# A change to a kernel

A Trainium2 kernel in Tile. Each change is traced through the code before it is run; then its result is given, and at the end why.

## The inputs

From the reference program:

~~~python
D_MODEL = 1024
BATCH = 1
SEQ = 256
DEPTH = 2
N_MIXERS = 3
GDN_DK = 128
GDN_DV = 128
GDN_HEADS = D_MODEL // GDN_DK
GDN_CONV = 4
GDN_CHUNK = 64
GDN_QK = GDN_HEADS * GDN_DK
GDN_V = GDN_HEADS * GDN_DV
GDN_IN = 2 * GDN_QK + 2 * GDN_V + 2 * GDN_HEADS
MOBA_DH = 128
MOBA_HEADS = D_MODEL // MOBA_DH
MOBA_BLOCK = 256
MOBA_TOPK = 3
MOBA_QBLOCK = 16
ROPE_THETA = 500000.0
ROPE_DIMS = MOBA_DH // 4
RET_DK = 256
RET_DV = 512
RET_HEADS = D_MODEL // RET_DK
RET_CHUNK = 128
XPOS_BASE = 10000.0
D_FF = ((8 * D_MODEL + 3 * 256 - 1) // (3 * 256)) * 256
DEEPNORM_ALPHA = (2 * DEPTH) ** 0.25
DEEPNORM_BETA = (8 * DEPTH) ** -0.25
LN_EPS = 1e-5
NORM_EPS = 1e-6
NEG_INF = -1e30
F32 = jnp.float32
kernel_name = 'hybrid_gdn_moba_retention_deepnorm'
_drawn_inputs = setup_inputs
def setup_inputs(seed: int = 0) -> dict:
    key = jax.random.key(seed)
    ks = jax.random.split(key, 24)
    n_a = len(range(0, DEPTH, N_MIXERS))
    n_b = len(range(1, DEPTH, N_MIXERS))
    n_c = len(range(2, DEPTH, N_MIXERS))
    def dense(k, shape, fan_in, gain=1.0):
        return jax.random.normal(k, shape, F32) * (gain * fan_in ** -0.5)
    def gain(k, shape):
        return 1.0 + 0.02 * jax.random.normal(k, shape, F32)
    x = jax.random.normal(ks[0], (BATCH, SEQ, D_MODEL), F32)
    a_w_in = dense(ks[1], (n_a, D_MODEL, GDN_IN), D_MODEL)
    a_conv = dense(ks[2], (n_a, GDN_CONV, 2 * GDN_QK + GDN_V), GDN_CONV)
    a_a_log = jnp.log(jax.random.uniform(ks[3], (n_a, GDN_HEADS), F32, 1.0, 16.0))
    dt = jnp.exp(jax.random.uniform(ks[4], (n_a, GDN_HEADS), F32, math.log(1e-3), math.log(1e-1)))
    a_dt_bias = dt + jnp.log(-jnp.expm1(-dt))
    a_norm_g = gain(ks[5], (n_a, GDN_DV))
    a_w_out = dense(ks[6], (n_a, GDN_V, D_MODEL), GDN_V, DEEPNORM_BETA)
    b_w_qkv = dense(ks[7], (n_b, D_MODEL, 3 * MOBA_HEADS * MOBA_DH), D_MODEL)
    b_w_out = dense(ks[8], (n_b, MOBA_HEADS * MOBA_DH, D_MODEL), MOBA_HEADS * MOBA_DH, DEEPNORM_BETA)
    c_w_in = dense(ks[9], (n_c, D_MODEL, 2 * RET_HEADS * RET_DK + 2 * RET_HEADS * RET_DV), D_MODEL)
    c_gn_g = gain(ks[10], (n_c, RET_HEADS * RET_DV))
    c_w_out = dense(ks[11], (n_c, RET_HEADS * RET_DV, D_MODEL), RET_HEADS * RET_DV, DEEPNORM_BETA)
    f_w13 = dense(ks[12], (DEPTH, D_MODEL, 2 * D_FF), D_MODEL)
    f_w2 = dense(ks[13], (DEPTH, D_FF, D_MODEL), D_FF, DEEPNORM_BETA)
    ln1_g = gain(ks[14], (DEPTH, D_MODEL))
    ln1_b = 0.02 * jax.random.normal(ks[15], (DEPTH, D_MODEL), F32)
    ln2_g = gain(ks[16], (DEPTH, D_MODEL))
    ln2_b = 0.02 * jax.random.normal(ks[17], (DEPTH, D_MODEL), F32)
    return {'x': x, 'a_w_in': a_w_in, 'a_conv': a_conv, 'a_a_log': a_a_log, 'a_dt_bias': a_dt_bias,
            'a_norm_g': a_norm_g, 'a_w_out': a_w_out, 'b_w_qkv': b_w_qkv, 'b_w_out': b_w_out,
            'c_w_in': c_w_in, 'c_gn_g': c_gn_g, 'c_w_out': c_w_out, 'f_w13': f_w13, 'f_w2': f_w2,
            'ln1_g': ln1_g, 'ln1_b': ln1_b, 'ln2_g': ln2_g, 'ln2_b': ln2_b}
def setup_inputs(seed=0):
    import zlib
    import numpy as np
    out = dict(_drawn_inputs(seed))
    spreads = {}
    factors = {'a_norm_g': 21.988}
    for name, (base, spread) in spreads.items():
        noise = np.random.default_rng([zlib.crc32(name.encode()), seed]).standard_normal(out[name].shape)
        drawn = base * np.exp(spread * noise) if base else spread * noise
        out[name] = jnp.asarray(drawn.astype(out[name].dtype))
    for name, factor in factors.items():
        out[name] = (out[name] * factor).astype(out[name].dtype)
    return out
~~~

## The kernel

This version passes the check below.

~~~python
import math
from contextlib import ExitStack
import numpy as np
import concourse.bass as bass
import concourse.tile as tile
from concourse import mybir
from concourse._compat import with_exitstack
F32 = mybir.dt.float32
F32R = mybir.dt.float32r
AF = mybir.ActivationFunctionType
OP = mybir.AluOpType
AX = mybir.AxisListType
P = 128
D = 1024
SEQ = 256
NT = SEQ // P
KT = D // P
H = 8
HC = 2 * H
DFF = 2816
NFF = DFF // P
ALPHA = 4.0 ** 0.25
SCALE = 128.0 ** -0.5
NEG = -1e30
WCOLS = 2048
NB8 = 9
DEBUG = True
NT2 = 6
NRAW = 3
NHL = 4
NPIECE = 4
NCHUNK = 102
LN_W0 = 2
LN_W1 = 1
@with_exitstack
def trunk_kernel(ctx: ExitStack, tc: tile.TileContext, xT, xtok, wst, wgate, conv, alog, dtb,
                 normg, lnp, lnpT, rope, out):
    nc = tc.nc
    cst = ctx.enter_context(tc.tile_pool(name="cst", bufs=1))
    wp = ctx.enter_context(tc.tile_pool(name="wp", bufs=1))
    big = ctx.enter_context(tc.tile_pool(name="big", bufs=1))
    wk = ctx.enter_context(tc.tile_pool(name="wk", bufs=2))
    psum = ctx.enter_context(tc.tile_pool(name="psum", bufs=1, space=bass.MemoryType.PSUM))
    dram = ctx.enter_context(tc.tile_pool(name="dram", bufs=1, space=bass.MemoryType.DRAM))
    ctx.enter_context(tc.manual_schedule())
    def b8(name, shape, dtype=F32):
        return big.tile(shape, dtype, tag="b8", name=name, bufs=NB8)
    def t2(name, shape=(P, 512)):
        return wk.tile(list(shape), F32, tag="t2", name=name, bufs=NT2)
    def bank(tag, name):
        return psum.tile([P, 512], F32, tag=tag, name=name, bufs=4)
    def quad(tag, name):
        return bank(tag, name).rearrange("p (a b) -> p a b", a=4)
    def act(out_, in_, func=AF.Copy, **kw):
        nc.scalar.activation(out_, in_, func, **kw)
    def tt(out_, a, b, op):
        nc.vector.tensor_tensor(out_, a, b, op=op)
    def stt(out_, a, s, b, op0, op1, **kw):
        nc.vector.scalar_tensor_tensor(out_, a, s, b, op0=op0, op1=op1, **kw)
    def split(hi, lo, src):
        act(hi, src)
        tt(lo, src, hi.bitcast(F32), OP.subtract)
    class Stream:
        def __init__(self):
            self.raw, self.hi, self.lo = {}, {}, {}
            self.loaded = self.piece = self.freed = 0
        def load(self):
            i = self.loaded
            self.loaded += 1
            self.raw[i] = wp.tile([P, WCOLS], F32, tag="raw", name=f"raw{i}", bufs=NRAW)
            n = 4 if i < 1 else 1
            w = WCOLS // n
            for s in range(n):
                nc.sync.dma_start(self.raw[i][:, s * w:(s + 1) * w], wst[i, :, s * w:(s + 1) * w])
        def step(self, n):
            while n:
                i, s = divmod(self.piece, NPIECE)
                if i >= NCHUNK or i >= self.freed + NHL:
                    return
                while self.loaded < NCHUNK and self.loaded <= i:
                    self.load()
                if s == 0:
                    self.hi[i] = wp.tile([P, WCOLS], F32R, tag="hi", name=f"hi{i}", bufs=NHL)
                    self.lo[i] = wp.tile([P, WCOLS], F32R, tag="lo", name=f"lo{i}", bufs=NHL)
                w = WCOLS // NPIECE
                c = slice(s * w, (s + 1) * w)
                split(self.hi[i][:, c], self.lo[i][:, c], self.raw[i][:, c])
                self.piece += 1
                n -= 1
                if s == NPIECE - 1:
                    del self.raw[i]
                    while self.loaded < NCHUNK and self.loaded <= i + NRAW:
                        self.load()
        def get(self, i):
            while self.piece < (i + 1) * NPIECE:
                assert i < self.freed + NHL, (i, self.freed)
                self.step(1)
            return self.hi[i], self.lo[i]
        def free(self, n=1):
            for _ in range(n):
                del self.hi[self.freed], self.lo[self.freed]
                self.freed += 1
    ws = Stream()
    threads = []
    def spawn(gen, wait=0):
        threads.append([gen, wait])
    ticks = [0]
    def DBG(*a):
        if DEBUG:
            print(ticks[0], *a)
    def tick():
        ticks[0] += 1
        ws.step(2)
        for t in list(threads):
            t[1] -= 1
            while t[1] <= 0:
                try:
                    t[1] += next(t[0])
                except StopIteration:
                    threads.remove(t)
                    break
    done = set()
    def until(*names):
        n = 0
        while not done.issuperset(names):
            tick()
            n += 1
        if n:
            DBG(f"until {names}: {n} idle ticks")
    def drain():
        while threads:
            tick()
    def proj_w(ps, chunk, f, nf):
        w = nf * P
        hi, lo = (c.rearrange("p (k c) -> p k c", c=w) for c in chunk)
        c = slice(f * P, (f + 1) * P)
        n = 0
        for k in range(KT):
            for a, b in ((hi, xTh), (hi, xTl), (lo, xTh)):
                nc.tensor.matmul(ps, a[:, k, c], b[:, k], start=(n == 0), stop=(n == 3 * KT - 1))
                n += 1
            if k % 4 == 3:
                tick()
    def proj_x(ps, chunks, t):
        ts = slice(t * P, (t + 1) * P)
        n = 0
        for j, ch in enumerate(chunks):
            hi, lo = (c.rearrange("p (k c) -> p k c", c=512) for c in ch)
            for k in range(4):
                for a, b in ((xTh, hi), (xTl, hi), (xTh, lo)):
                    nc.tensor.matmul(ps, a[:, 4 * j + k, ts], b[:, k], start=(n == 0), stop=(n == 3 * KT - 1))
                    n += 1
                if k % 2 == 1:
                    tick()
    def acc_out(acc, ot, chunk, k, t, first, last):
        ts = slice(t * P, (t + 1) * P)
        hi, lo = (c.rearrange("p (k c) -> p k c", c=D) for c in chunk)
        oh, ol = ot
        for n in range(2):
            c = slice(n * 512, (n + 1) * 512)
            nc.tensor.matmul(acc[t][n], oh[:, ts], hi[:, k, c], start=first, stop=False)
            nc.tensor.matmul(acc[t][n], ol[:, ts], hi[:, k, c], start=False, stop=False)
            nc.tensor.matmul(acc[t][n], oh[:, ts], lo[:, k, c], start=False, stop=last)
        tick()
    def layer_norm(t, acc, hres, gb, hnew, yy, row, outp=None):
        y = yy[:, t]
        mv = wk.tile([P, 8], F32, tag="lnmv", name=f"lnmv{row}{t}", bufs=4)
        st = wk.tile([P, 2, 6], F32, tag="lnst", name=f"lnst{row}{t}", bufs=2)
        for n in range(2):
            c = slice(n * 512, (n + 1) * 512)
            stt(y[:, c], hres[:, t, c], ALPHA, acc[t][n], OP.mult, OP.add)
            nc.vector.bn_stats(st[:, n], y[:, c])
        nc.vector.bn_aggr(mv[:, 0:2], st)
        nc.vector.tensor_scalar(mv[:, 2:3], mv[:, 1:2], 1e-5, None, op0=OP.add)
        nc.gpsimd.tensor_tensor(mv[:, 3:4], mv[:, 2:3], nhalf[:, 0:1], op=OP.pow)
        stt(mv[:, 4:5], mv[:, 0:1], -1.0, mv[:, 3:4], OP.mult, OP.mult)
        if outp is not None:
            for n in range(2):
                c = slice(n * 512, (n + 1) * 512)
                act(y[:, c], y[:, c], AF.Identity, scale=mv[:, 3:4], bias=mv[:, 4:5])
                tt(y[:, c], y[:, c], gb[:, 0, c], OP.mult)
                tt(hnew[:, t, c], y[:, c], gb[:, 1, c], OP.add)
                nc.sync.dma_start(outp[t * P:(t + 1) * P, c], hnew[:, t, c])
            return
        ts = slice(t * P, (t + 1) * P)
        yield LN_W0
        for n in range(2):
            c = slice(n * 512, (n + 1) * 512)
            act(y[:, c], y[:, c], AF.Identity, scale=mv[:, 3:4], bias=mv[:, 4:5])
        yield LN_W1
        for n in range(2):
            ps = quad("P", f"lnT{row}{t}{n}")
            for j in range(4):
                nc.tensor.transpose(ps[:, j], y[:, n * 512 + j * P:n * 512 + (j + 1) * P], ident)
            xf = t2(f"lnx{row}{t}{n}").rearrange("p (a b) -> p a b", a=4)
            for j in range(4):
                k = 4 * n + j
                g, b = gbT[:, row, 0, k:k + 1], gbT[:, row, 1, k:k + 1]
                if j % 2:
                    act(xf[:, j], ps[:, j], AF.Identity, scale=g, bias=b)
                else:
                    nc.vector.tensor_scalar(xf[:, j], ps[:, j], g, b, op0=OP.mult, op1=OP.add)
            split(xTh[:, 4 * n:4 * n + 4, ts], xTl[:, 4 * n:4 * n + 4, ts], xf)
        done.add(("x", row, t))
        nc.gpsimd.tensor_tensor(hnew[:, t], y, gb[:, 0], op=OP.mult)
        nc.gpsimd.tensor_tensor(hnew[:, t], hnew[:, t], gb[:, 1], op=OP.add)
    def load_gb(row):
        gb = b8(f"gb{row}", [P, 2, D])
        nc.scalar.dma_start(gb.rearrange("p a b -> p (a b)"),
                            bass.AP(tensor=lnp.tensor, offset=lnp.offset + 2 * row * D, ap=[[0, P], [1, 2 * D]]))
        return gb
    def new_acc(name):
        return [[bank("A", f"{name}{t}{n}") for n in range(2)] for t in range(2)]
    ws.load()
    xraw = b8("xraw", [P, KT, SEQ])
    for s in range(4):
        nc.scalar.dma_start(xraw[:, 2 * s:2 * s + 2], xT[:, 2 * s:2 * s + 2])
    wg = cst.tile([P, KT, 16], F32, name="wg")
    nc.scalar.dma_start(wg, wgate)
    cw = cst.tile([P, 24, 4], F32, name="cw")
    nc.scalar.dma_start(cw, conv)
    al = cst.tile([P, 2, H], F32, name="al")
    nc.scalar.dma_start(al[:, 0], bass.AP(tensor=alog.tensor, offset=alog.offset, ap=[[0, P], [1, H]]))
    nc.scalar.dma_start(al[:, 1], bass.AP(tensor=dtb.tensor, offset=dtb.offset, ap=[[0, P], [1, H]]))
    ng = cst.tile([P, 1], F32, name="ng")
    nc.scalar.dma_start(ng, normg)
    rp = cst.tile([32, 2, SEQ], F32, name="rp")
    nc.scalar.dma_start(rp, rope)
    gbT = cst.tile([P, 4, 2, KT], F32, name="gbT")
    nc.scalar.dma_start(gbT, lnpT)
    ones = cst.tile([P, P], F32, name="ones")
    nc.gpsimd.memset(ones, 1.0)
    ident = cst.tile([P, P], F32, name="ident")
    nc.gpsimd.affine_select(ident, ones, pattern=[[-1, P]], compare_op=OP.is_equal, fill=0.0, base=0,
                            channel_multiplier=1)
    upper = cst.tile([P, P], F32, name="upper")
    nc.gpsimd.affine_select(upper, ones, pattern=[[1, P]], compare_op=OP.is_ge, fill=0.0, base=0,
                            channel_multiplier=-1)
    cmask = cst.tile([P, 2 * P], F32, name="cmask")
    nc.gpsimd.memset(cmask, 0.0)
    nc.gpsimd.affine_select(cmask[:, P:], cmask[:, P:], pattern=[[-1, P]], compare_op=OP.is_ge, fill=NEG,
                            base=0, channel_multiplier=1)
    m16T = cst.tile([P, P], F32, name="m16T")
    nc.gpsimd.memset(m16T, 0.0)
    for b in range(4):
        nc.gpsimd.memset(m16T[32 * b:32 * b + 16, 32 * b + 16:32 * b + 32], 1.0)
    mask16 = cst.tile([P, P], F32, name="mask16")
    phalf = cst.tile([P, HC], F32, name="phalf")
    nc.gpsimd.memset(phalf, 0.5)
    nhalf = cst.tile([P, HC], F32, name="nhalf")
    nc.gpsimd.memset(nhalf, -0.5)
    xTh = big.tile([P, KT, SEQ], F32R, tag="xTh", name="xTh", bufs=1)
    xTl = big.tile([P, KT, SEQ], F32R, tag="xTl", name="xTl", bufs=1)
    for s in range(4):
        split(xTh[:, 2 * s:2 * s + 2], xTl[:, 2 * s:2 * s + 2], xraw[:, 2 * s:2 * s + 2])
        ws.step(1)
    stage = cst.tile([P, 2, H, 2], F32, name="stage")
    beta, gc = stage[:, 0], stage[:, 1]
    e2 = cst.tile([P, H, 2], F32, name="e2")
    e2f = e2.rearrange("p h c -> p (h c)")
    bB = cst.tile([P, 16], F32, name="bB")
    big_t = {}
    X = b8("X", [P, HC, P])
    V = b8("V", [P, HC, P])
    xB = cst.tile([P, 16, 16], F32, name="xB")
    def gates():
        pg = bank("A", "pgate")
        for k in range(KT):
            nc.tensor.matmul(pg[:16, :SEQ], wg[:, k], xraw[:, k], start=(k == 0), stop=(k == KT - 1))
        gsb = cst.tile([16, SEQ], F32, name="gsb")
        nc.vector.tensor_copy(gsb, pg[:16, :SEQ])
        yield 1
        pg2 = bank("A", "pgate2")
        for c in range(2):
            nc.tensor.transpose(pg2[:, 16 * c:16 * c + 16], gsb[:, c * P:(c + 1) * P], ident[:16, :16])
        nc.tensor.transpose(pg2[:, 128:256], m16T, ident)
        nc.vector.tensor_copy(mask16, pg2[:, 128:256])
        ba = cst.tile([P, 2, H, 2], F32, name="ba")
        nc.vector.tensor_copy(ba, pg2[:, :32].rearrange("p (c s h) -> p s h c", c=2, s=2))
        gt = cst.tile([P, 5, H, 2], F32, name="gt")
        act(gt[:, 0], ba[:, 0], AF.Exp, scale=-1.0)
        xa = gt[:, 1]
        tt(xa, ba[:, 1], al[:, 1, :, None].to_broadcast([P, H, 2]), OP.add)
        act(gt[:, 2], xa, AF.Abs)
        act(gt[:, 2], gt[:, 2], AF.Exp, scale=-1.0)
        ea = cst.tile([P, H], F32, name="ea")
        act(ea, al[:, 0], AF.Exp)
        nc.vector.tensor_scalar(gt[:, 0], gt[:, 0], 1.0, None, op0=OP.add)
        nc.vector.reciprocal(beta, gt[:, 0])
        nc.vector.tensor_scalar(gt[:, 3], gt[:, 2], 2.0, None, op0=OP.add)
        nc.vector.reciprocal(gt[:, 3], gt[:, 3])
        tt(gt[:, 2], gt[:, 2], gt[:, 3], OP.mult)
        tt(gt[:, 3], gt[:, 2], gt[:, 2], OP.mult)
        nc.vector.tensor_scalar(gt[:, 4], gt[:, 3], 1.0 / 15, 1.0 / 13, op0=OP.mult, op1=OP.add)
        for m in (11, 9, 7, 5, 3, 1):
            tt(gt[:, 4], gt[:, 4], gt[:, 3], OP.mult)
            nc.vector.tensor_scalar(gt[:, 4], gt[:, 4], 1.0 / m, None, op0=OP.add)
        stt(gt[:, 4], gt[:, 4], 2.0, gt[:, 2], OP.mult, OP.mult)
        stt(gt[:, 4], xa, 0.0, gt[:, 4], OP.max, OP.add)
        gg = cst.tile([P, H, 2], F32, name="gg")
        stt(gg, gt[:, 4], -1.0, ea[:, :, None].to_broadcast([P, H, 2]), OP.mult, OP.mult)
        yield 3
        ggf = gg.rearrange("p h c -> p (h c)")
        pc = bank("A", "pcum")
        nc.tensor.matmul(pc[:, 0:16], upper, ggf, start=True, stop=True)
        nc.tensor.matmul(pc[:, 16:32], ones, ggf, start=True, stop=True)
        nc.vector.tensor_copy(gc, pc[:, 0:16].rearrange("p (h c) -> p h c", c=2))
        tt(e2, pc[:, 16:32].rearrange("p (h c) -> p h c", c=2), gc, OP.subtract)
        act(e2, e2, AF.Exp)
        done.add("e2")
        yield 1
        pst = bank("A", "pstage")
        nc.tensor.transpose(pst[:32, :P], stage.rearrange("p a h c -> p (a h c)"), ident)
        stT = cst.tile([32, P], F32, name="stT")
        nc.vector.tensor_copy(stT, pst[:32, :P])
        d1 = dram.tile([32, P], F32, name="d1")
        nc.gpsimd.dma_start(d1, stT)
        grow = big_t["grow"] = b8("grow", [P, HC, P])
        nc.gpsimd.dma_start(grow.rearrange("p a b -> p (a b)"),
                            bass.AP(tensor=d1.tensor, offset=d1.offset + 16 * P, ap=[[0, P], [1, HC * P]]))
        for b in range(8):
            nc.gpsimd.dma_start(bB[16 * b:16 * b + 16], bass.AP(tensor=d1.tensor, offset=d1.offset + 16 * b,
                                                               ap=[[P, 16], [1, 16]]))
        dT = big_t["dT"] = b8("dT", [P, HC, P])
        gcb = gc.rearrange("p h c -> p (h c)")[:, :, None]
        nc.gpsimd.tensor_tensor(dT, grow, gcb.to_broadcast([P, HC, P]), op=OP.subtract)
        nc.gpsimd.affine_select(dT, dT, pattern=[[0, HC], [1, P]], compare_op=OP.is_ge, fill=NEG, base=0,
                                channel_multiplier=-1)
        yield 5
        act(dT, dT, AF.Exp)
        act(grow, grow, AF.Exp)
        done.add("decay")
        for t in (X, V, xB):
            nc.gpsimd.memset(t, 0.0)
    def conv_silu(dst, ps, ft0, name):
        y = t2(f"cy{name}", (P, 2, SEQ))
        for f in range(2):
            act(y[:, f], ps[:, f], AF.Copy, scale=cw[:, ft0 + f, 3:4])
        for f in range(2):
            w = cw[:, ft0 + f]
            for s in (1, 2, 3):
                stt(y[:, f, s:], ps[:, f, :SEQ - s], w[:, 3 - s:4 - s], y[:, f, s:], OP.mult, OP.add)
        act(dst, y, AF.Silu)
    def to_tokens(src, name):
        ps = quad("A", f"pt{name}")
        for i in range(4):
            nc.tensor.transpose(ps[:, i], src[:, i // 2, (i % 2) * P:(i % 2 + 1) * P], ident)
        return ps
    def sumsq(ps, ss, j, name):
        for i in range(4):
            sq = wk.tile([P, P], F32, tag="sq", name=f"sq{name}{i}")
            act(sq, ps[:, i], AF.Square, accum_out=ss[:, 4 * j + i:4 * j + i + 1])
    kT = b8("kT", [P, H, SEQ])
    ssk = cst.tile([P, HC], F32, name="ssk")
    ssq = cst.tile([P, HC], F32, name="ssq")
    nk = cst.tile([P, HC], F32, name="nk")
    eq = cst.tile([P, HC], F32, name="eq")
    kd0 = cst.tile([P, H, P], F32, name="kd0")
    dG = dram.tile([8, HC, 16, 16], F32, name="dG")
    def keys(j, ps):
        conv_silu(kT[:, 2 * j:2 * j + 2], ps, 8 + 2 * j, f"k{j}")
        yield 4
        while "e2" not in done:
            yield 1
        pt = to_tokens(kT[:, 2 * j:2 * j + 2], f"k{j}")
        sumsq(pt, ssk, j, f"k{j}")
        for i in range(2):
            act(kd0[:, 2 * j + i], pt[:, 2 * i], scale=e2f[:, 4 * j + 2 * i:4 * j + 2 * i + 1])
        while "decay" not in done:
            yield 1
        if j == 0:
            big_t["gdT"] = b8("gdT", [P, HC, P])
        pg = quad("A", f"gram{j}")
        for i in range(4):
            kc = kT[:, 2 * j + i // 2, (i % 2) * P:(i % 2 + 1) * P]
            nc.tensor.matmul(pg[:, i], kc, kc, start=True, stop=True)
        gdT = big_t["gdT"]
        tt(gdT[:, 4 * j:4 * j + 4], pg, big_t["dT"][:, 4 * j:4 * j + 4], OP.mult)
        if j == 3:
            for b in range(8):
                q = nc.gpsimd if b % 2 else nc.sync
                q.dma_start(dG[b].rearrange("a j i -> j a i"), gdT[16 * b:16 * b + 16, :, 16 * b:16 * b + 16])
            spawn(inverse(), 5)
    def inverse():
        DBG("inverse")
        gdT = big_t["gdT"]
        nc.vector.tensor_scalar(nk, ssk, 1e-6, None, op0=OP.add)
        nc.gpsimd.tensor_tensor(nk, nk, phalf, op=OP.pow)
        done.add("nk")
        gB = cst.tile([P, 16, 16], F32, name="gB")
        nc.sync.dma_start(gB.rearrange("p a b -> p (a b)"),
                          bass.AP(tensor=dG.tensor, offset=dG.offset, ap=[[256, P], [1, 256]]))
        yield 3
        xBT = cst.tile([P, 16, 16], F32, name="xBT")
        cB = cst.tile([P, 2, 16], F32, name="cB")
        diag = gB.rearrange("p a b -> p (a b)")[:, 0:256:17]
        nc.vector.tensor_scalar(cB[:, 0], diag, 1e-6, None, op0=OP.add)
        nc.vector.reciprocal(cB[:, 0], cB[:, 0])
        tt(cB[:, 0], cB[:, 0], bB, OP.mult)
        nc.vector.tensor_scalar(cB[:, 1], cB[:, 0], -1.0, None, op0=OP.mult)
        tt(gB, gB, cB[:, 1, None, :].to_broadcast([P, 16, 16]), OP.mult)
        nc.vector.tensor_copy(xB.rearrange("p a b -> p (a b)")[:, 0:256:17], cB[:, 0])
        tB = cst.tile([P, 256], F32, name="tB")
        for i in range(1, 16):
            t3 = tB[:, :i * i].rearrange("p (a b) -> p a b", a=i)
            tt(t3, xB[:, :i, :i].rearrange("p j c -> p c j"), gB[:, None, :i, i].to_broadcast([P, i, i]), OP.mult)
            nc.vector.tensor_reduce(xB[:, i, :i], t3, axis=AX.X, op=OP.add)
            if i % 4 == 3:
                yield 1
        nc.vector.tensor_copy(xBT, xB.rearrange("p a b -> p b a"))
        yield 1
        dX = dram.tile([8, HC, 16, 16], F32, name="dX")
        dXT = dram.tile([8, HC, 16, 16], F32, name="dXT")
        for q, d, s in ((nc.sync, dX, xB), (nc.gpsimd, dXT, xBT)):
            q.dma_start(bass.AP(tensor=d.tensor, offset=d.offset, ap=[[256, P], [1, 256]]),
                        s.rearrange("p a b -> p (a b)"))
        yield 2
        for q, d, dst in ((nc.sync, dX, X), (nc.gpsimd, dXT, V)):
            for b in range(8):
                r = slice(16 * b, 16 * b + 16)
                q.dma_start(dst[r, :, r], d[b].rearrange("a i c -> i a c"))
        yield 4
        DBG("doubling")
        for lv in (16, 32, 64):
            ys = {}
            for j in range(4):
                s = slice(4 * j, 4 * j + 4)
                py = mm4("A", f"py{lv}{j}", gdT[:, s], X[:, s])
                ys[j] = t2(f"ys{lv}{j}", (P, 4, P))
                if lv == 16:
                    tt(ys[j], py, mask16[:, None, :].to_broadcast([P, 4, P]), OP.mult)
                else:
                    act(ys[j], py)
                if j % 2:
                    yield 1
            for j in range(4):
                s = slice(4 * j, 4 * j + 4)
                if lv == 64:
                    pz = mm4("A", f"pz{lv}{j}", ys[j], V[:, s])
                    act(V[0:64, s, 64:128], pz[0:64, :, 64:128], scale=-1.0)
                else:
                    pz = mm4("A", f"pz{lv}{j}", V[:, s], ys[j])
                    if lv == 16:
                        tt(X[:, s], X[:, s], pz, OP.subtract)
                    else:
                        for b in (0, 64):
                            nc.vector.tensor_scalar(X[b + 32:b + 64, s, b:b + 32], pz[b + 32:b + 64, :, b:b + 32],
                                                    -1.0, None, op0=OP.mult)
                if j % 2:
                    yield 1
            if lv == 64:
                break
            for j in range(4):
                s = slice(4 * j, 4 * j + 4)
                pv = quad("A", f"pv{lv}{j}")
                for i in range(4):
                    nc.tensor.transpose(pv[:, i], X[:, 4 * j + i], ident)
                act(V[:, s], pv)
                if j % 2:
                    yield 1
        spawn(core(0), 2)
        spawn(core(1), 3)
    def mm4(tag, name, lhs, rhs):
        ps = quad(tag, name)
        for i in range(4):
            nc.tensor.matmul(ps[:, i], lhs[:, i], rhs[:, i], start=True, stop=True)
        return ps
    def queries(j, ps):
        if j == 0:
            big_t["qT"] = b8("qT", [P, H, SEQ])
            big_t["aT"] = b8("aT", [P, HC, P])
        qT, aT, dT, grow = (big_t[n] for n in ("qT", "aT", "dT", "grow"))
        conv_silu(qT[:, 2 * j:2 * j + 2], ps, 2 * j, f"q{j}")
        yield 4
        sumsq(to_tokens(qT[:, 2 * j:2 * j + 2], f"q{j}"), ssq, j, f"q{j}")
        pa = quad("A", f"pa{j}")
        for i in range(4):
            c = slice((i % 2) * P, (i % 2 + 1) * P)
            nc.tensor.matmul(pa[:, i], kT[:, 2 * j + i // 2, c], qT[:, 2 * j + i // 2, c], start=True, stop=True)
        tt(aT[:, 4 * j:4 * j + 4], pa, dT[:, 4 * j:4 * j + 4], OP.mult)
        if j == 3:
            yield 1
            g1 = grow.rearrange("p (h c) t -> p h c t", c=2)[:, :, 1]
            nc.gpsimd.tensor_tensor(kT[:, :, P:], kT[:, :, P:], g1, op=OP.mult)
            nc.gpsimd.tensor_tensor(qT[:, :, P:], qT[:, :, P:], g1, op=OP.mult)
            nc.vector.tensor_scalar(eq, ssq, 1e-6, 128.0 * 1e-6, op0=OP.add, op1=OP.mult)
    def values(j, ps):
        if j == 0:
            big_t["nv"] = b8("nv", [P, HC, P])
        vt = t2(f"vt{j}", (P, 2, SEQ))
        conv_silu(vt, ps, 16 + 2 * j, f"v{j}")
        yield 4
        while "nk" not in done:
            yield 1
        pt = to_tokens(vt, f"v{j}")
        for i in range(4):
            act(big_t["nv"][:, 4 * j + i], pt[:, i], scale=nk[:, 4 * j + i:4 * j + i + 1])
    ms = cst.tile([P, 3, 2, H], F32, name="ms")
    eqv = eq.rearrange("p (h c) -> p c h", c=2)
    oT = {}
    def core(G):
        hs = slice(4 * G, 4 * G + 4)
        Vv, Av, nvv = (t.rearrange("p (h c) t -> p c h t", c=2) for t in (V, big_t["aT"], big_t["nv"]))
        k1, q1 = kT[:, hs, P:], big_t["qT"][:, hs, P:]
        if "oc" not in big_t:
            big_t["oc"] = b8("oc", [P, 2, D])
        oc = big_t["oc"]
        def sb(name, ps):
            t = t2(f"{name}{G}", (P, 4, P))
            act(t, ps)
            return t
        def fin(c, ps):
            o = oc[:, c, 512 * G:512 * G + 512].rearrange("p (h d) -> p h d", h=4)
            nc.vector.tensor_copy(o, ps)
            for i in range(4):
                sq = wk.tile([P, P], F32, tag="sq", name=f"so{G}{c}{i}")
                act(sq, o[:, i], AF.Square, accum_out=ms[:, 0, c, 4 * G + i:4 * G + i + 1])
            stt(ms[:, 1, c, hs], ms[:, 0, c, hs], 1.0 / 128, eqv[:, c, hs], OP.mult, OP.add)
            nc.gpsimd.tensor_tensor(ms[:, 2, c, hs], ms[:, 1, c, hs], nhalf[:, :4], op=OP.pow)
        DBG("core", G)
        u0 = sb("u0", mm4("A", f"pu0{G}", Vv[:, 0, hs], nvv[:, 0, hs]))
        yield 2
        s1 = sb("s1", mm4("A", f"ps1{G}", kd0[:, hs], u0))
        po0 = mm4("A", f"po0{G}", Av[:, 0, hs], u0)
        yield 2
        pk = mm4("A", f"pk{G}", k1, s1)
        r1 = t2(f"r1{G}", (P, 4, P))
        tt(r1, nvv[:, 1, hs], pk, OP.subtract)
        fin(0, po0)
        yield 2
        u1 = sb("u1", mm4("A", f"pu1{G}", Vv[:, 1, hs], r1))
        yield 2
        po = quad("A", f"po1{G}")
        for i in range(4):
            nc.tensor.matmul(po[:, i], q1[:, i], s1[:, i], start=True, stop=False)
            nc.tensor.matmul(po[:, i], Av[:, 1, 4 * G + i], u1[:, i], start=False, stop=True)
        fin(1, po)
        done.add(f"core{G}")
    def gate_out(G, t, pz):
        if "oTh" not in oT:
            oT["oTh"] = b8("oTh", [P, KT, SEQ], F32R)
            oT["oTl"] = b8("oTl", [P, KT, SEQ], F32R)
        sz = t2(f"sz{G}{t}")
        act(sz, pz, AF.Silu)
        while f"core{G}" not in done:
            yield 1
        yield 1
        oc = big_t["oc"]
        for i in range(4):
            h = 4 * G + i
            o = oc[:, t, h * P:(h + 1) * P]
            stt(o, o, ms[:, 2, t, h:h + 1], sz[:, i * P:(i + 1) * P], OP.mult, OP.mult)
        yield 1
        po = quad("P", f"poT{G}{t}")
        for i in range(4):
            nc.tensor.transpose(po[:, i], oc[:, t, (4 * G + i) * P:(4 * G + i + 1) * P], ident)
        ts = slice(t * P, (t + 1) * P)
        oh = oT["oTh"][:, 4 * G:4 * G + 4, ts]
        act(oh, po, scale=ng[:, 0:1])
        stt(oT["oTl"][:, 4 * G:4 * G + 4, ts], po, ng[:, 0:1], oh.bitcast(F32), OP.mult, OP.subtract)
        for i in range(4):
            done.add(("wo", t, 4 * G + i))
    ci = 0
    for which in (keys, queries, values):
        for j in range(4):
            ch = ws.get(ci)
            ps = bank("P", f"pc{ci}").rearrange("p (a b) -> p a b", a=2)
            for f in range(2):
                proj_w(ps[:, f], ch, f, 2)
                if ci == 0 and f == 0:
                    spawn(gates())
            ws.free()
            ci += 1
            spawn(which(j, ps))
    for G in range(2):
        ch = [ws.get(ci + i) for i in range(2)]
        for t in range(2):
            pz = bank("P", f"pz{G}{t}")
            proj_x(pz, ch, t)
            spawn(gate_out(G, t, pz))
        ws.free(2)
        ci += 2
    xres = b8("xres", [P, 2, D])
    nc.sync.dma_start(xres, xtok)
    def out_proj_norm(ot, hres, row, order, name):
        nonlocal ci
        gb, hnew, yy = load_gb(row), b8(f"h{row}", [P, 2, D]), b8(f"y{row}", [P, 2, D])
        acc = new_acc(name)
        for t in range(2):
            for k in order:
                until((name, t, k))
                ch = ws.get(ci + k // 2)
                acc_out(acc, (ot[0][:, k], ot[1][:, k]), ch, k % 2, t, k == order[0], k == order[-1])
                if t == 1 and k % 2 == 1:
                    ws.free()
            spawn(layer_norm(t, acc, hres, gb, hnew, yy, row))
        ci += 4
        return hnew
    def ffn(li, hres, row, outp=None):
        nonlocal ci
        hts = {}
        def ht(f):
            if f // 4 not in hts:
                hts[f // 4] = b8(f"ht{li}_{f}", [P, 2, 4, SEQ], F32R)
            t = hts[f // 4]
            return t[:, 0, f % 4], t[:, 1, f % 4]
        def first(t, pg, pu):
            sg = t2(f"sg{li}{t}")
            act(sg, pg, AF.Silu)
            yield 1
            tt(sg, sg, pu, OP.mult)
            yield 2
            ps = quad("P", f"pt{li}{t}")
            for j in range(4):
                nc.tensor.transpose(ps[:, j], sg[:, j * P:(j + 1) * P], ident)
            ts = slice(t * P, (t + 1) * P)
            split(hts[0][:, 0, :, ts], hts[0][:, 1, :, ts], ps)
            for j in range(4):
                done.add((f"ht{li}", t, j))
        def act_mul(f, ps):
            sg = t2(f"sgw{li}{f}", (P, SEQ))
            act(sg, ps[:, 0], AF.Silu)
            tt(sg, sg, ps[:, 1], OP.mult)
            yield 1
            split(*ht(f), sg)
            for t in range(2):
                done.add((f"ht{li}", t, f))
        ht(0)
        for t in range(2):
            until(("x", 2 * li, t))
            pg = bank("P", f"pg{li}{t}")
            proj_x(pg, [ws.get(ci), ws.get(ci + 1)], t)
            if t == 1:
                ws.free(2)
            pu = bank("P", f"pu{li}{t}")
            proj_x(pu, [ws.get(ci + 2), ws.get(ci + 3)], t)
            spawn(first(t, pg, pu))
        ws.free(2)
        ci += 4
        acc = new_acc(f"acc{li}")
        def ff(f):
            nonlocal ci
            ch = ws.get(ci)
            ps = bank("P", f"pf{li}{f}").rearrange("p (a b) -> p a b", a=2)
            for j in range(2):
                proj_w(ps[:, j], ch, j, 2)
            ws.free()
            ci += 1
            spawn(act_mul(f, ps))
        for p in range(7):
            ff(4 + 2 * p)
            ff(5 + 2 * p)
            ch = ws.get(ci)
            for k in range(2):
                for t in range(2):
                    until((f"ht{li}", t, 2 * p + k))
                    acc_out(acc, ht(2 * p + k), ch, k, t, p == 0 and k == 0, False)
            ws.free()
            ci += 1
        for f in range(18, 22):
            ff(f)
        gb, hnew, yy = load_gb(row), b8(f"h{row}", [P, 2, D]), b8(f"y{row}", [P, 2, D])
        for t in range(2):
            for f in range(14, 22):
                until((f"ht{li}", t, f))
                acc_out(acc, ht(f), ws.get(ci + (f - 14) // 2), f % 2, t, False, f == 21)
                if t == 1 and f % 2 == 1:
                    ws.free()
            spawn(layer_norm(t, acc, hres, gb, hnew, yy, row, outp=outp))
        ci += 4
        return hnew
    h1 = out_proj_norm((oT["oTh"], oT["oTl"]), xres, 0, list(range(KT)), "wo")
    h2 = ffn(0, h1, 1)
    vv = b8("vv", [P, 2, D])
    for t in range(2):
        for G in range(2):
            until(("x", 1, t))
            pv = bank("P", f"pv{t}{G}")
            proj_x(pv, [ws.get(ci + 2 * G), ws.get(ci + 2 * G + 1)], t)
            act(vv[:, t, 512 * G:512 * G + 512], pv)
            if t == 1:
                ws.free(2)
    ci += 4
    aTh = b8("aTh", [P, KT, SEQ], F32R)
    aTl = b8("aTl", [P, KT, SEQ], F32R)
    def attention(h, ps):
        qk = t2(f"qk{h}", (P, 2, SEQ))
        act(qk, ps)
        sw = t2(f"sw{h}", (32, 2, SEQ))
        nc.gpsimd.dma_start(sw[0:16], qk[16:32])
        nc.gpsimd.dma_start(sw[16:32], qk[0:16])
        tt(qk[0:32], qk[0:32], rp[:, 0, None, :].to_broadcast([32, 2, SEQ]), OP.mult)
        yield 3
        tt(sw, sw, rp[:, 1, None, :].to_broadcast([32, 2, SEQ]), OP.mult)
        tt(qk[0:32], qk[0:32], sw, OP.add)
        yield 2
        sc = bank("A", f"sc{h}")
        nc.tensor.matmul(sc[:, 0:128], qk[:, 0, 0:P], qk[:, 1, 0:P], start=True, stop=True)
        nc.tensor.matmul(sc[:, 128:384], qk[:, 0, P:], qk[:, 1], start=True, stop=True)
        pm = t2(f"pm{h}", (P, 384))
        mx = wk.tile([P, 8], F32, tag="mx", name=f"mx{h}", bufs=4)
        for n, (c, m) in enumerate(((slice(0, 128), cmask[:, P:]), (slice(128, 384), cmask))):
            nc.vector.tensor_tensor_reduce(pm[:, c], sc[:, c], m, 1.0, 0.0, OP.add, OP.max, mx[:, n:n + 1])
        nc.vector.tensor_scalar(mx[:, 2:4], mx[:, 0:2], -SCALE, None, op0=OP.mult)
        for n, c in enumerate((slice(0, 128), slice(128, 384))):
            act(pm[:, c], pm[:, c], AF.Exp, bias=mx[:, 2 + n:3 + n], scale=SCALE, accum_out=mx[:, 4 + n:5 + n])
        yield 1
        nc.vector.reciprocal(mx[:, 6:8], mx[:, 4:6])
        for n, c in enumerate((slice(0, 128), slice(128, 384))):
            nc.vector.tensor_scalar(pm[:, c], pm[:, c], mx[:, 6 + n:7 + n], None, op0=OP.mult)
        yield 1
        pt = bank("A", f"pT{h}")
        for i in range(3):
            nc.tensor.transpose(pt[:, i * P:(i + 1) * P], pm[:, i * P:(i + 1) * P], ident)
        pT = t2(f"pT{h}", (P, 384))
        act(pT, pt[:, :384])
        yield 1
        po = bank("A", f"po{h}")
        hd = slice(h * P, (h + 1) * P)
        nc.tensor.matmul(po[:, :256], vv[:, 0, hd], pT[:, 0:256], start=True, stop=False)
        nc.tensor.matmul(po[:, 128:256], vv[:, 1, hd], pT[:, 256:384], start=False, stop=True)
        split(aTh[:, h], aTl[:, h], po[:, :256])
        for t in range(2):
            done.add(("bo", t, h))
    for h in range(H):
        ch = ws.get(ci)
        ps = bank("P", f"pqk{h}").rearrange("p (a b) -> p a b", a=2)
        for j in range(2):
            proj_w(ps[:, j], ch, j, 2)
        ws.free()
        ci += 1
        spawn(attention(h, ps))
    h3 = out_proj_norm((aTh, aTl), h2, 2, list(range(KT)), "bo")
    ffn(1, h3, 3, outp=out)
    drain()
def _kchunk(w, c0, cols):
    k = w.shape[0] // P
    return w[:, c0:c0 + cols].reshape(k, P, cols).transpose(1, 0, 2).reshape(P, k * cols)
def _weights(i):
    w = i["a_w_in"][0]
    ch = []
    for base in (1024, 0, 2048):
        ch += [_kchunk(w, base + 256 * j, 256) for j in range(4)]
    for g in range(2):
        ch += [_kchunk(w[512 * s:512 * s + 512], 3072 + 512 * g, 512) for s in range(2)]
    ch += [_kchunk(i["a_w_out"][0][256 * j:256 * j + 256], 0, D) for j in range(4)]
    def ffn(l):
        w13, w2 = i["f_w13"][l], i["f_w2"][l]
        c = []
        for base in (0, DFF):
            c += [_kchunk(w13[512 * s:512 * s + 512], base, 512) for s in range(2)]
        def ff(f):
            gu = np.concatenate([w13[:, f * P:(f + 1) * P], w13[:, DFF + f * P:DFF + (f + 1) * P]], 1)
            return _kchunk(gu, 0, 256)
        def dn(p):
            return _kchunk(w2[256 * p:256 * p + 256], 0, D)
        for p in range(7):
            c += [ff(4 + 2 * p), ff(5 + 2 * p), dn(p)]
        c += [ff(f) for f in range(18, 22)]
        c += [dn(p) for p in range(7, 11)]
        return c
    ch += ffn(0)
    w = i["b_w_qkv"][0]
    for g in range(2):
        ch += [_kchunk(w[512 * s:512 * s + 512], 2048 + 512 * g, 512) for s in range(2)]
    for h in range(H):
        ch.append(_kchunk(np.concatenate([w[:, h * P:(h + 1) * P], w[:, D + h * P:D + (h + 1) * P]], 1), 0, 256))
    ch += [_kchunk(i["b_w_out"][0][256 * j:256 * j + 256], 0, D) for j in range(4)]
    ch += ffn(1)
    return np.ascontiguousarray(np.stack(ch))
def _rope():
    half = 16
    inv = np.power(np.float32(500000.0), -np.arange(half, dtype=np.float32) / np.float32(half)).astype(np.float32)
    ang = np.arange(SEQ, dtype=np.float32)[None, :] * inv[:, None]
    c, s = np.cos(ang).astype(np.float32), np.sin(ang).astype(np.float32)
    return np.ascontiguousarray(np.stack([np.concatenate([c, c], 0), np.concatenate([-s, s], 0)], 1))
def kernel(**inputs):
    import concourse.bacc as bacc
    from concourse.bass_utils import run_bass_kernel_spmd
    i = {k: np.asarray(v) for k, v in inputs.items()}
    x = i["x"][0]
    lnp = np.stack([i[f"ln{m}_{s}"][l] for l in range(2) for m in (1, 2) for s in "gb"])
    arrays = {
        "xT": x.T.reshape(KT, P, SEQ).transpose(1, 0, 2),
        "xtok": x.reshape(2, P, D).transpose(1, 0, 2),
        "wst": _weights(i),
        "wgate": i["a_w_in"][0][:, 4096:].reshape(KT, P, 16).transpose(1, 0, 2),
        "conv": i["a_conv"][0].reshape(4, 24, P).transpose(2, 1, 0),
        "alog": i["a_a_log"],
        "dtb": i["a_dt_bias"],
        "normg": i["a_norm_g"].reshape(P, 1),
        "lnp": lnp,
        "lnpT": lnp.reshape(4, 2, KT, P).transpose(3, 0, 1, 2),
        "rope": _rope(),
    }
    arrays = {k: np.ascontiguousarray(v) for k, v in arrays.items()}
    nc = bacc.Bacc("TRN2", target_bir_lowering=False, num_devices=1)
    args = [nc.dram_tensor(k, v.shape, F32, kind="ExternalInput").ap() for k, v in arrays.items()]
    out = nc.dram_tensor("out_0_dram", (SEQ, D), F32, kind="ExternalOutput").ap()
    with tile.TileContext(nc) as tc:
        trunk_kernel(tc, *args, out)
    r = run_bass_kernel_spmd(nc, [arrays], core_ids=[0])
    return r.results[0]["out_0_dram"].reshape(1, SEQ, D)
~~~

## The check

Each version is built for the chip and then run in the instruction-level simulator with its race detector on. The run must end, and the outputs must be finite and agree with the reference within bounds. A version can fail by a data race, a semaphore race, a deadlock, NaN or inf, wrong values, a read of memory that it has not written, or a refusal by the build. The simulator fills memory that was never written with NaN and refuses most reads of bytes that still belong to an earlier tile. Tile gives a tile its slot at its first write; tiles of one tag take their slots in the order in which the code first writes them, while other ready work may be reordered; a deadlock over slots is found when the kernel is built.

## Change 1, to the kernel above

~~~diff
--- before.py
+++ after.py
@@ -30,8 +30,8 @@
 NHL = 4
 NPIECE = 4
 NCHUNK = 102
-LN_W0 = 2
-LN_W1 = 1
+LN_W0 = 3
+LN_W1 = 3
 @with_exitstack
 def trunk_kernel(ctx: ExitStack, tc: tile.TileContext, xT, xtok, wst, wgate, conv, alog, dtb,
                  normg, lnp, lnpT, rope, out):
@@ -68,10 +68,13 @@
             i = self.loaded
             self.loaded += 1
             self.raw[i] = wp.tile([P, WCOLS], F32, tag="raw", name=f"raw{i}", bufs=NRAW)
-            n = 4 if i < 1 else 1
-            w = WCOLS // n
-            for s in range(n):
-                nc.sync.dma_start(self.raw[i][:, s * w:(s + 1) * w], wst[i, :, s * w:(s + 1) * w])
+            nc.sync.dma_start(self.raw[i], wst[i])
+        def first(self, s):
+            if s == 0:
+                self.loaded = 1
+                self.raw[0] = wp.tile([P, WCOLS], F32, tag="raw", name="raw0", bufs=NRAW)
+            c = slice(s * WCOLS // 4, (s + 1) * WCOLS // 4)
+            nc.sync.dma_start(self.raw[0][:, c], wst[0, :, c])
         def step(self, n):
             while n:
                 i, s = divmod(self.piece, NPIECE)
@@ -110,7 +113,7 @@
             print(ticks[0], *a)
     def tick():
         ticks[0] += 1
-        ws.step(2)
+        ws.step(1)
         for t in list(threads):
             t[1] -= 1
             while t[1] <= 0:
@@ -162,27 +165,32 @@
             nc.tensor.matmul(acc[t][n], ol[:, ts], hi[:, k, c], start=False, stop=False)
             nc.tensor.matmul(acc[t][n], oh[:, ts], lo[:, k, c], start=False, stop=last)
         tick()
-    def layer_norm(t, acc, hres, gb, hnew, yy, row, outp=None):
+    lnt = {}
+    def layer_norm(t, acc, hres, row, outp=None):
+        if t == 0:
+            lnt[row] = load_gb(row), b8(f"h{row}", [P, 2, D]), b8(f"y{row}", [P, 2, D])
+        gb, hnew, yy = lnt[row]
         y = yy[:, t]
         mv = wk.tile([P, 8], F32, tag="lnmv", name=f"lnmv{row}{t}", bufs=4)
         st = wk.tile([P, 2, 6], F32, tag="lnst", name=f"lnst{row}{t}", bufs=2)
         for n in range(2):
             c = slice(n * 512, (n + 1) * 512)
-            stt(y[:, c], hres[:, t, c], ALPHA, acc[t][n], OP.mult, OP.add)
+            stt(y[:, c], (lnt[hres][1] if hres in lnt else xres)[:, t, c], ALPHA, acc[t][n], OP.mult, OP.add)
             nc.vector.bn_stats(st[:, n], y[:, c])
         nc.vector.bn_aggr(mv[:, 0:2], st)
         nc.vector.tensor_scalar(mv[:, 2:3], mv[:, 1:2], 1e-5, None, op0=OP.add)
         nc.gpsimd.tensor_tensor(mv[:, 3:4], mv[:, 2:3], nhalf[:, 0:1], op=OP.pow)
-        stt(mv[:, 4:5], mv[:, 0:1], -1.0, mv[:, 3:4], OP.mult, OP.mult)
         if outp is not None:
             for n in range(2):
                 c = slice(n * 512, (n + 1) * 512)
-                act(y[:, c], y[:, c], AF.Identity, scale=mv[:, 3:4], bias=mv[:, 4:5])
-                tt(y[:, c], y[:, c], gb[:, 0, c], OP.mult)
-                tt(hnew[:, t, c], y[:, c], gb[:, 1, c], OP.add)
+                stt(y[:, c], y[:, c], mv[:, 0:1], gb[:, 0, c], OP.subtract, OP.mult)
+            for n in range(2):
+                c = slice(n * 512, (n + 1) * 512)
+                stt(hnew[:, t, c], y[:, c], mv[:, 3:4], gb[:, 1, c], OP.mult, OP.add)
                 nc.sync.dma_start(outp[t * P:(t + 1) * P, c], hnew[:, t, c])
             return
         ts = slice(t * P, (t + 1) * P)
+        stt(mv[:, 4:5], mv[:, 0:1], -1.0, mv[:, 3:4], OP.mult, OP.mult)
         yield LN_W0
         for n in range(2):
             c = slice(n * 512, (n + 1) * 512)
@@ -211,23 +219,25 @@
         return gb
     def new_acc(name):
         return [[bank("A", f"{name}{t}{n}") for n in range(2)] for t in range(2)]
-    ws.load()
     xraw = b8("xraw", [P, KT, SEQ])
     for s in range(4):
-        nc.scalar.dma_start(xraw[:, 2 * s:2 * s + 2], xT[:, 2 * s:2 * s + 2])
+        nc.sync.dma_start(xraw[:, 2 * s:2 * s + 2], xT[:, 2 * s:2 * s + 2])
+        ws.first(s)
     wg = cst.tile([P, KT, 16], F32, name="wg")
-    nc.scalar.dma_start(wg, wgate)
+    nc.sync.dma_start(wg, wgate)
+    ws.load()
+    al = cst.tile([P, 2, H], F32, name="al")
+    nc.sync.dma_start(al[:, 0], bass.AP(tensor=alog.tensor, offset=alog.offset, ap=[[0, P], [1, H]]))
+    nc.sync.dma_start(al[:, 1], bass.AP(tensor=dtb.tensor, offset=dtb.offset, ap=[[0, P], [1, H]]))
     cw = cst.tile([P, 24, 4], F32, name="cw")
-    nc.scalar.dma_start(cw, conv)
-    al = cst.tile([P, 2, H], F32, name="al")
-    nc.scalar.dma_start(al[:, 0], bass.AP(tensor=alog.tensor, offset=alog.offset, ap=[[0, P], [1, H]]))
-    nc.scalar.dma_start(al[:, 1], bass.AP(tensor=dtb.tensor, offset=dtb.offset, ap=[[0, P], [1, H]]))
+    nc.sync.dma_start(cw, conv)
+    ws.load()
     ng = cst.tile([P, 1], F32, name="ng")
-    nc.scalar.dma_start(ng, normg)
+    nc.sync.dma_start(ng, normg)
     rp = cst.tile([32, 2, SEQ], F32, name="rp")
-    nc.scalar.dma_start(rp, rope)
+    nc.sync.dma_start(rp, rope)
     gbT = cst.tile([P, 4, 2, KT], F32, name="gbT")
-    nc.scalar.dma_start(gbT, lnpT)
+    nc.sync.dma_start(gbT, lnpT)
     ones = cst.tile([P, P], F32, name="ones")
     nc.gpsimd.memset(ones, 1.0)
     ident = cst.tile([P, P], F32, name="ident")
@@ -299,7 +309,7 @@
         stt(gt[:, 4], xa, 0.0, gt[:, 4], OP.max, OP.add)
         gg = cst.tile([P, H, 2], F32, name="gg")
         stt(gg, gt[:, 4], -1.0, ea[:, :, None].to_broadcast([P, H, 2]), OP.mult, OP.mult)
-        yield 3
+        yield 5
         ggf = gg.rearrange("p h c -> p (h c)")
         pc = bank("A", "pcum")
         nc.tensor.matmul(pc[:, 0:16], upper, ggf, start=True, stop=True)
@@ -326,7 +336,7 @@
         nc.gpsimd.tensor_tensor(dT, grow, gcb.to_broadcast([P, HC, P]), op=OP.subtract)
         nc.gpsimd.affine_select(dT, dT, pattern=[[0, HC], [1, P]], compare_op=OP.is_ge, fill=NEG, base=0,
                                 channel_multiplier=-1)
-        yield 5
+        yield 7
         act(dT, dT, AF.Exp)
         act(grow, grow, AF.Exp)
         done.add("decay")
@@ -423,6 +433,7 @@
         DBG("doubling")
         for lv in (16, 32, 64):
             ys = {}
+            yield 1
             for j in range(4):
                 s = slice(4 * j, 4 * j + 4)
                 py = mm4("A", f"py{lv}{j}", gdT[:, s], X[:, s])
@@ -431,8 +442,7 @@
                     tt(ys[j], py, mask16[:, None, :].to_broadcast([P, 4, P]), OP.mult)
                 else:
                     act(ys[j], py)
-                if j % 2:
-                    yield 1
+            yield 1
             for j in range(4):
                 s = slice(4 * j, 4 * j + 4)
                 if lv == 64:
@@ -446,18 +456,15 @@
                         for b in (0, 64):
                             nc.vector.tensor_scalar(X[b + 32:b + 64, s, b:b + 32], pz[b + 32:b + 64, :, b:b + 32],
                                                     -1.0, None, op0=OP.mult)
-                if j % 2:
-                    yield 1
             if lv == 64:
                 break
+            yield 1
             for j in range(4):
                 s = slice(4 * j, 4 * j + 4)
                 pv = quad("A", f"pv{lv}{j}")
                 for i in range(4):
                     nc.tensor.transpose(pv[:, i], X[:, 4 * j + i], ident)
                 act(V[:, s], pv)
-                if j % 2:
-                    yield 1
         spawn(core(0), 2)
         spawn(core(1), 3)
     def mm4(tag, name, lhs, rhs):
@@ -584,7 +591,6 @@
     nc.sync.dma_start(xres, xtok)
     def out_proj_norm(ot, hres, row, order, name):
         nonlocal ci
-        gb, hnew, yy = load_gb(row), b8(f"h{row}", [P, 2, D]), b8(f"y{row}", [P, 2, D])
         acc = new_acc(name)
         for t in range(2):
             for k in order:
@@ -593,9 +599,8 @@
                 acc_out(acc, (ot[0][:, k], ot[1][:, k]), ch, k % 2, t, k == order[0], k == order[-1])
                 if t == 1 and k % 2 == 1:
                     ws.free()
-            spawn(layer_norm(t, acc, hres, gb, hnew, yy, row))
+            spawn(layer_norm(t, acc, hres, row))
         ci += 4
-        return hnew
     def ffn(li, hres, row, outp=None):
         nonlocal ci
         hts = {}
@@ -659,18 +664,16 @@
             ci += 1
         for f in range(18, 22):
             ff(f)
-        gb, hnew, yy = load_gb(row), b8(f"h{row}", [P, 2, D]), b8(f"y{row}", [P, 2, D])
         for t in range(2):
             for f in range(14, 22):
                 until((f"ht{li}", t, f))
                 acc_out(acc, ht(f), ws.get(ci + (f - 14) // 2), f % 2, t, False, f == 21)
                 if t == 1 and f % 2 == 1:
                     ws.free()
-            spawn(layer_norm(t, acc, hres, gb, hnew, yy, row, outp=outp))
+            spawn(layer_norm(t, acc, hres, row, outp=outp))
         ci += 4
-        return hnew
-    h1 = out_proj_norm((oT["oTh"], oT["oTl"]), xres, 0, list(range(KT)), "wo")
-    h2 = ffn(0, h1, 1)
+    out_proj_norm((oT["oTh"], oT["oTl"]), None, 0, list(range(KT)), "wo")
+    ffn(0, 0, 1)
     vv = b8("vv", [P, 2, D])
     for t in range(2):
         for G in range(2):
@@ -684,37 +687,37 @@
     aTh = b8("aTh", [P, KT, SEQ], F32R)
     aTl = b8("aTl", [P, KT, SEQ], F32R)
     def attention(h, ps):
-        qk = t2(f"qk{h}", (P, 2, SEQ))
+        w = b8(f"at{h}", [P, 4, 512])
+        qk, sw = (w[:, i].rearrange("p (a b) -> p a b", a=2) for i in range(2))
+        sw = sw[0:32]
+        pm, pT = w[:, 2, :384], w[:, 3, :384]
         act(qk, ps)
-        sw = t2(f"sw{h}", (32, 2, SEQ))
-        nc.gpsimd.dma_start(sw[0:16], qk[16:32])
-        nc.gpsimd.dma_start(sw[16:32], qk[0:16])
+        nc.sync.dma_start(sw[0:16], qk[16:32])
+        nc.sync.dma_start(sw[16:32], qk[0:16])
         tt(qk[0:32], qk[0:32], rp[:, 0, None, :].to_broadcast([32, 2, SEQ]), OP.mult)
-        yield 3
+        yield 4
         tt(sw, sw, rp[:, 1, None, :].to_broadcast([32, 2, SEQ]), OP.mult)
         tt(qk[0:32], qk[0:32], sw, OP.add)
-        yield 2
+        yield 3
         sc = bank("A", f"sc{h}")
         nc.tensor.matmul(sc[:, 0:128], qk[:, 0, 0:P], qk[:, 1, 0:P], start=True, stop=True)
         nc.tensor.matmul(sc[:, 128:384], qk[:, 0, P:], qk[:, 1], start=True, stop=True)
-        pm = t2(f"pm{h}", (P, 384))
         mx = wk.tile([P, 8], F32, tag="mx", name=f"mx{h}", bufs=4)
         for n, (c, m) in enumerate(((slice(0, 128), cmask[:, P:]), (slice(128, 384), cmask))):
             nc.vector.tensor_tensor_reduce(pm[:, c], sc[:, c], m, 1.0, 0.0, OP.add, OP.max, mx[:, n:n + 1])
         nc.vector.tensor_scalar(mx[:, 2:4], mx[:, 0:2], -SCALE, None, op0=OP.mult)
         for n, c in enumerate((slice(0, 128), slice(128, 384))):
             act(pm[:, c], pm[:, c], AF.Exp, bias=mx[:, 2 + n:3 + n], scale=SCALE, accum_out=mx[:, 4 + n:5 + n])
-        yield 1
+        yield 2
         nc.vector.reciprocal(mx[:, 6:8], mx[:, 4:6])
         for n, c in enumerate((slice(0, 128), slice(128, 384))):
             nc.vector.tensor_scalar(pm[:, c], pm[:, c], mx[:, 6 + n:7 + n], None, op0=OP.mult)
-        yield 1
+        yield 2
         pt = bank("A", f"pT{h}")
         for i in range(3):
             nc.tensor.transpose(pt[:, i * P:(i + 1) * P], pm[:, i * P:(i + 1) * P], ident)
-        pT = t2(f"pT{h}", (P, 384))
         act(pT, pt[:, :384])
-        yield 1
+        yield 2
         po = bank("A", f"po{h}")
         hd = slice(h * P, (h + 1) * P)
         nc.tensor.matmul(po[:, :256], vv[:, 0, hd], pT[:, 0:256], start=True, stop=False)
@@ -730,8 +733,8 @@
         ws.free()
         ci += 1
         spawn(attention(h, ps))
-    h3 = out_proj_norm((aTh, aTl), h2, 2, list(range(KT)), "bo")
-    ffn(1, h3, 3, outp=out)
+    out_proj_norm((aTh, aTl), 1, 2, list(range(KT)), "bo")
+    ffn(1, 2, 3, outp=out)
     drain()
 def _kchunk(w, c0, cols):
     k = w.shape[0] // P
~~~

### Trace

1. The diff, in order.
- `LN_W0`, `LN_W1` become 3 and 3.
- `load()` issues one DMA per raw chunk; `first(s)` loads raw0 in quarters (tag raw, 3 slots).
- `tick()` splits one weight piece, formerly two.
- `layer_norm` creates gb, h and y (tag b8, 9 slots) itself, looks up `hres` in `lnt`, and rewrites the final scale.
- Input loads move to the sync queue, with two added `ws.load()`.
- `gates` waits 5 and 7 ticks, formerly 3 and 5.
- The doubling in `inverse` has fewer yields.
- `out_proj_norm` and `ffn` drop their allocations and return values.
- `attention` puts qk, sw, pm and pT in one b8 tile `at{h}`, swaps through sync, and waits longer.

2. Raw stream: does the preload overrun three slots? `first(0)` sets `loaded = 1`, and the two `load()` calls write raw1 and raw2, which fills 3 slots. The last piece of chunk 0 then runs `while self.loaded <= i + NRAW`, 3 <= 3, so raw3 is issued after the last split of raw0. In the middle, chunk 50 loads raw53. At the end, `loaded < NCHUNK` stops at 102. The four quarters cover 4 × 512 = 2048 columns. Nothing is left open.

3. One piece per tick: can a consumer see an unsplit chunk? `get(i)` loops `while self.piece < (i + 1) * NPIECE`, so missing pieces are issued there. Its assert `i < self.freed + NHL` depends on frees alone, and those did not move. This closes.

4. Layer norm names. `None in lnt` is false, so row 0 reads `xres`; rows 1, 2 and 3 read `lnt[0][1]`, `lnt[1][1]` and `lnt[2][1]`. The t=0 thread runs a tick after its spawn and fills `lnt[row]` before the t=1 thread exists. The final form is (y - mean) * g, then * rstd + b, which is the same algebra; mv[:, 3:4] is written by the pow before it is read. The [P, 1] scalars and SBUF operands are legal for VectorE.

5. `attention` b8 slots. A head's thread lasts 3 + 3 + 2 + 2 + 2 = 12 ticks, and heads start every 4. At a start on the closing tick of an older head, the older thread runs first. At most 4 `at` tiles plus vv, aTh, aTl and h1 give 8 of 9. Rows 32 to 127 of the sw region are unwritten, but `sw = sw[0:32]` never reads them. Closed.

6. Tick arithmetic, needed for the changed yields. A thread spawned with wait 0 has value -1 at its first run, so its first `yield 4` resumes 3 ticks later; later yields resume exactly n ticks on. `proj_w` ticks at k = 3 and 7, so each of the twelve chunks takes 4 ticks: chunk c covers ticks 4c+1 to 4c+4.

7. `gates` is spawned after tick 2 and runs at tick 3, where `yield 1` brings the value to 0 and it continues at once. `yield 5` leads to tick 8 ("e2"), `yield 1` to 9, `yield 7` to 16 ("decay"). keys(0) arrives at 8, behind gates in the list, so it finds "e2"; it and keys(1) wait until 16, and keys(2) reaches 16 itself. keys(3) starts at 17 and resumes at 20, with both names present. Does this delay the inverse? It does not: `spawn(inverse(), 5)` happens in tick 20, so inverse starts at 25.

8. `inverse`: 25, then 28, four yields in the row loop to 32, then 33, 35, 39 ("doubling").
- lv 16: py at 40, pz at 41, pv at 42.
- lv 32: 43, 44, 45.
- lv 64: py at 46, pz at 47, then the break.
`spawn(core(0), 2)` runs at 49 and `spawn(core(1), 3)` at 50. The old loops took 6 + 6 + 4 = 16 ticks, putting the cores at 57 and 58.

9. Do the t2 tiles fit 6 slots there? At tick 40 vt0 (live 37 to 40) plus four ys makes 5; at 43 vt1 plus four, at 46 vt2 plus four, also 5. Each py is copied out before the next needs a bank. It fits.

10. Are all core inputs written by ticks 49 and 50? V is finished at 47. The scaling of kT and qT is at 37: queries(3) starts at 33, resumes at 36, then yields 1. aT is complete at 36 and kd0 at 20. Another operand is nv, written in `values` by `act(big_t["nv"][:, 4 * j + i], pt[:, i], scale=nk...)`.

11. `values(j)` follows chunk 8 + j. Starts are 37, 41, 45, 49; after `yield 4` the writes fall at 40, 44, 48, 52. "nk" is present since 25, so it adds nothing. core(0) at 49 reads heads 0 to 3, indices 0 to 7, written at 40 and 44: good.

12. core(1) at 50 issues `mm4("A", f"pu0{G}", Vv[:, 0, hs], nvv[:, 0, hs])` with hs = 4:8. With i = 2 and 3 it reads nv indices 12 and 14. Those belong to values(3), whose activations are emitted only at tick 52. Does any line hold core(1) back? `core` has no `while ... not in done` on values, only the spawn wait of 3. In emission order the matmul comes before the write, so the dependency recorded is write-after-read, and nothing makes the read wait. The old start at 58 lay after 52; the shortened doubling removed that margin.

13. What lies in those bytes? nv took its b8 slot at tick 40 with the writes of indices 0 to 3. The first nine b8 tiles (xraw, kT, grow, dT, X, V, gdT, qT, aT) already account for nine slots, so nv takes a released one, left by xraw, grow or dT. Indices 12 and 14 still hold the earlier tile's bytes at tick 50.

14. b8 space elsewhere: 8 live when aT starts, 7 with nv, and 8 or fewer around oTh and oTl. No slot cycle shows, so the build is expected to finish and the run to reach this matmul.

15. Forecast: every place checked closes except core(1), where head 6 and 7 values are read two ticks before they are emitted, on every schedule. The likely first report is a read of bytes not yet written in nv that still belong to an earlier tile. NaN or wrong values would be only its consequences.

Verdict before the run: it reads memory that it has not written, or goes out of bounds (chance of passing: 3 in 100).

### Result

The version read memory that it had not written, or went out of bounds.

~~~text
RuntimeError: Attempt to read data for sbuf tensor nv_1123 (id: 126) accessed memory that's potentially conflicting with
  - xraw_74 (line 47, id: 6)
~~~

## Trying a fix

Steps 10 to 13 found it. The message's `nv_1123` is the tile that `core(1)` reads for heads 6 and 7 at tick 50, before `values(3)` writes them at 52; `xraw_74` is the b8 tile whose bytes remain there. `core` needs a `done` name from `values`, as `gate_out` has from `core`.

~~~diff
--- before.py
+++ after.py
@@ -503,4 +503,5 @@
         for i in range(4):
             act(big_t["nv"][:, 4 * j + i], pt[:, i], scale=nk[:, 4 * j + i:4 * j + i + 1])
+        done.add(("nv", j))
     ms = cst.tile([P, 3, 2, H], F32, name="ms")
     eqv = eq.rearrange("p (h c) -> p c h", c=2)
@@ -525,4 +526,6 @@
             stt(ms[:, 1, c, hs], ms[:, 0, c, hs], 1.0 / 128, eqv[:, c, hs], OP.mult, OP.add)
             nc.gpsimd.tensor_tensor(ms[:, 2, c, hs], ms[:, 1, c, hs], nhalf[:, :4], op=OP.pow)
+        while not done.issuperset((("nv", 2 * G), ("nv", 2 * G + 1))):
+            yield 1
         DBG("core", G)
         u0 = sb("u0", mm4("A", f"pu0{G}", Vv[:, 0, hs], nvv[:, 0, hs]))
~~~

`core(1)` stands before `values(3)` in the thread list, so it goes on at tick 53 with all of nv emitted; `core(0)` still starts at 49. The delay moves `core(1)` to 53 through 61 beside sz tiles. The recounted t2 peak is 5 of 6, at tick 55, and b8 reaches 8 of 9 when oTh and oTl are written at 59. `gate_out` waits for `core1` by name. A second fault hidden in the later layers is the remaining risk. Chance of passing: 86 in 100.

The patched version passed the check.

The run confirms that the read now follows the writes in `nv`; the patched version was not run on a chip. It cures the fault and keeps the shortened doubling, giving up three ticks of `core(1)`'s earlier start. The guards work together, so neither hunk is proven alone. The forecast's "b8 reaches 8 of 9 when oTh and oTl are written at 59" is false: `gate_out(0, 1)` writes `oTh` and `oTl` first, at tick 58, and with `V`, `qT`, `aT` and `oc` they make 6. `aT` and `qT` still reach `core` guarded by timing alone.

## Why change 1 failed

The deciding rule is that a read waits for a write only if the write is emitted before the read. Before the change the read was just as unguarded; sixteen ticks of doubling alone kept it behind the write. A chip would be harmed too, since no semaphore would hold the matmul for the later activations, and it would compute with other data (not run).

The trace in hindsight. Step 12, with the schedule of steps 8 and 11, decided it, and a recount agrees.

Step 13 left the earlier owner open among `xraw`, `grow` and `dT`; the message settles `xraw`. It also settles that the build finished, as step 14 expected. The patched version passed, so no second fault was hidden behind this one in the check.

To carry over. When yields are removed from one generator thread, recount the emission tick of every tile its successors read, down to the last slice written by another thread, and look for a `done` flag that guards that read rather than a spawn delay.
